# Transformer block with attention, recurrent mixing, memory cross-attention and routed experts

A Trainium2 kernel in Tile, and a series of changes to it. Each change is traced through the code, then its result is given.

One pool `S` of 51 slots of 4 KiB per partition, all under tag `s`, holds nearly every working tile, while PSUM is shared by the tags `b1` (four single banks) and `b2` (two double banks). `Weights` streams 1024-column pieces from DRAM in the order of `pieces`: it loads raw tiles `load_ahead` pieces ahead, splits each into a rounded part `h` on ScalarE and a remainder `l` on VectorE, and hands the pairs out through `take`. `mm3` turns each product into three TensorE matmuls of these parts. Projections go to DRAM (`qk_d`, `v_d`), `head_load` brings them back head by head for attention, and the recurrent branch, cross-attention and routing follow. The expert loop gathers up to 96 tokens per expert, runs `ex_gu`, `ex_at` and `ex_down`, and adds the rows to the output; semaphores derived from the tile accesses order all of it, and a slot returns to the pool after its tile's last accessor.

## The inputs

The reference program's inputs, by name, type and shape:

~~~text
x: float32 [1, 1024, 1024]
mem: float32 [1, 256, 1024]
positions: int32 [1, 1024]
norm_mix: float32 [1, 1024]
w_in: float32 [1, 1024, 7168]
conv_w: float32 [1, 4, 1024]
conv_b: float32 [1, 1024]
lru_wa: float32 [1, 8, 128, 128]
lru_ba: float32 [1, 1024]
lru_wx: float32 [1, 8, 128, 128]
lru_bx: float32 [1, 1024]
lru_lambda: float32 [1, 1024]
w_lru_o: float32 [1, 1024, 1024]
q_norm: float32 [1, 64]
k_norm: float32 [1, 64]
lambda_q1: float32 [1, 64]
lambda_k1: float32 [1, 64]
lambda_q2: float32 [1, 64]
lambda_k2: float32 [1, 64]
subln: float32 [1, 128]
w_attn_o: float32 [1, 1024, 1024]
w_out: float32 [1, 1024, 1024]
norm_cx: float32 [1, 1024]
norm_mem: float32 [1, 1024]
w_cq: float32 [1, 1024, 512]
w_ckv: float32 [1, 1024, 1024]
cq_norm: float32 [1, 128]
ck_norm: float32 [1, 128]
w_co: float32 [1, 512, 1024]
norm_ffn: float32 [1, 1024]
w_group: float32 [1, 1024, 4]
b_group: float32 [1, 4]
w_router: float32 [1, 1024, 32]
b_router: float32 [1, 32]
w_gate_up: float32 [1, 32, 1024, 1024]
w_down: float32 [1, 32, 512, 1024]
~~~

## The kernel

This version passes the check below. Parts that the changes do not touch are left out, as marked.

~~~python
import math
from contextlib import ExitStack
import numpy as np
import concourse.bass as bass
import concourse.tile as tile
from concourse import mybir
from concourse._compat import with_exitstack
from concourse.masks import make_identity
F32 = mybir.dt.float32
F32R = mybir.dt.float32r
BF = mybir.dt.bfloat16
I32 = mybir.dt.int32
AF = mybir.ActivationFunctionType
OP = mybir.AluOpType
AX = mybir.AxisListType
PSUM = bass.MemoryType.PSUM
T = 1024
D = 1024
P = 128
NB = T // P
NH = 8
NE = 32
MT = 256
CAP = 96
EPS = 1e-6
NEG = -1e30
INV_FREQ = [math.exp(float(np.float32(-math.log(500000.0)) * np.float32(i) / np.float32(8))) for i in range(8)]
LAMBDA_INIT = 0.2
C_NMIX, C_NMEM = 0, 8
C_CW = 16
C_CB, C_BA, C_BX, C_LAM = 48, 56, 64, 72
C_QN, C_KN, C_SUB, C_CQ, C_CK, C_BR = 80, 81, 82, 83, 84, 85
NVEC = 86
R_GC, R_GS, R_L = 0, 64, 128
NROW = 384
class Weights:
    def __init__(self, nc, tc, pool, pieces):
        self.nc, self.tc, self.pool, self.pieces = nc, tc, pool, pieces
        self.raw, self.hl, self.h_ins, self.dma = {}, {}, [], []
        self.flying = 0
        self.loaded = self.split = self.used = 0
        self.load_ahead, self.split_ahead = 2, 2
        self.anchor, self.want, self.last, self.floor = None, False, None, None
    def after(self, ins, to, sync=False):
        self.tc.add_manual_dep(
            ins.ins, to.ins.name,
            mybir.DependencyInfo(mybir.DependencyClass.Sync if sync else mybir.DependencyClass.NoSync,
                                 mybir.DependencyReason.DATA),
            reason="bound the run-ahead of the weight stream")
    def load(self):
        while self.loaded < min(len(self.pieces), self.split + self.load_ahead):
            i = self.loaded
            t = self.pool.tile([P, 1024], F32, tag="s", name=f"wraw{i}")
            d = self.nc.sync.dma_start(t, self.pieces[i])
            j = min(i - self.load_ahead, self.split - 1)
            if j >= 0:
                self.after(d, self.h_ins[j])
            if self.floor is not None:
                self.after(d, self.floor)
            self.dma.append(d)
            if self.flying and i >= self.flying:
                self.after(d, self.dma[i - self.flying], sync=True)
            self.raw[i] = t
            self.loaded += 1
    def split_one(self):
        nc, i = self.nc, self.split
        if i >= self.loaded:
            self.load_ahead = max(self.load_ahead, 1)
            self.load()
        raw = self.raw.pop(i)
        h = self.pool.tile([P, 1024], F32R, tag="s", name=f"wh{i}")
        l = self.pool.tile([P, 1024], F32R, tag="s", name=f"wl{i}")
        ins = nc.scalar.activation(h, raw, AF.Copy)
        if self.anchor is not None:
            self.after(ins, self.anchor)
        self.h_ins.append(ins)
        nc.vector.tensor_sub(l, raw, h.bitcast(F32))
        self.hl[i] = (h, l)
        self.split += 1
        self.load()
    def prefetch(self, n):
        self.floor, self.load_ahead = self.last, n
        self.load()
    def seen(self, ins):
        self.last = ins
        if self.want:
            self.anchor, self.want = ins, False
    def tick(self, n=100):
        self.load()
        for _ in range(n):
            if self.split < min(len(self.pieces), self.used + self.split_ahead):
                self.split_one()
    def take(self, n=1):
        while self.split < self.used + n:
            self.split_one()
        r = [self.hl.pop(self.used + j) for j in range(n)]
        self.used += n
        self.want = True
        return r
@with_exitstack
def block_kernel(ctx, tc, a):
    nc = tc.nc
    NS = 51
    cp = ctx.enter_context(tc.tile_pool(name="cp", bufs=1))
    S = ctx.enter_context(tc.tile_pool(name="S", bufs=NS))
    sm = ctx.enter_context(tc.tile_pool(name="sm", bufs=4))
    GB = 0
    pb1 = ctx.enter_context(tc.tile_pool(name="pb1", bufs=4 - GB, space=PSUM))
    if GB:
        pbg = ctx.enter_context(tc.tile_pool(name="pbg", bufs=GB, space=PSUM))
    pb2 = ctx.enter_context(tc.tile_pool(name="pb2", bufs=2, space=PSUM))
    dp = ctx.enter_context(tc.tile_pool(name="dp", bufs=1, space=bass.MemoryType.DRAM))
    V, A, G, E = nc.vector, nc.scalar, nc.gpsimd, nc.tensor
    def slot(name, dt=F32, shape=(P, 1024)):
        return S.tile(list(shape), dt, tag="s", name=name)
    def bank(name, dt=F32, shape=(P, 512)):
        return pb1.tile(list(shape), dt, tag="b1", name=name)
    def bank2(name, dt=F32, shape=(P, 1024)):
        return pb2.tile(list(shape), dt, tag="b2", name=name)
    def f(x):
        return x.bitcast(F32)
    def mm3(out, lh, ll, rh, rl, start, stop):
        W.seen(E.matmul(out, lh, rh, start=start, stop=False))
        E.matmul(out, lh, rl, start=False, stop=False)
        E.matmul(out, ll, rh, start=False, stop=stop)
    pieces = []
    wqk, wv, wcm = a["w_qk"], a["w_v"], a["w_cm"]
    order = [("v", 0), ("qk", 0), ("qk", 1)]
    for i in range(1, 4):
        order += [("qk", 2 * i), ("v", i), ("qk", 2 * i + 1)] if i < 3 else [("qk", 6), ("qk", 7), ("v", 3)]
    for kind, i in order:
        src = wqk if kind == "qk" else wv
        pieces += [src[i, 0], src[i, 1]]
    pieces += [wcm[24 + j] for j in range(8)] + [wcm[16 + j] for j in range(8)]
    EARLY = [1, 4]
    for c in EARLY:
        pieces += [wcm[c], wcm[8 + c]]
    LSEQ = ("I00 I01 I02 G00 X00 G01 I10 I11 X01 G10 X02 I20 X03 I12 G11 G20 X10 I21 I22 X11 X12 G21 "
            "X13 I30 X20 I31 I32 X21 G30 X22 G31 X23 I40 X30 I41 X31 I42 G40 X32 mr G41 X33 I50 X40 "
            "I51 X41 I52 G50 X42 G51 X43 I60 X50 I61 X51 I62 G60 X52 mk G61 X53 I70 X60 I71 X61 s2 "
            "I72 G70 X62 G71 mv o X70 X71 X63 X72 mt X73 ").split()
    for op in LSEQ:
        if op[0] == "I" and op[2] == "0" and int(op[1]) not in EARLY:
            pieces += [wcm[int(op[1])]]
        if op[0] == "G" and op[2] == "0" and int(op[1]) not in EARLY:
            pieces += [wcm[8 + int(op[1])]]
        if op in ("mk", "mv"):
            pieces += [a["w_ckv"][op == "mv", j] for j in range(4)]
    pieces += [a["w_ao"][j] for j in range(8)]
    pieces += [a["w_lo"][j] for j in range(8)]
    for hf in range(2):
        pieces += [a["w_out"][hf, j] for j in range(4)]
    pieces += [a["w_cq"][j] for j in range(4)]
    pieces += [a["w_co"][j] for j in range(4)]
    for e in range(NE + 1):
        if e < NE:
            pieces += [a["w_gu"][e, k * P:(k + 1) * P, :] for k in range(8)]
        if e > 0:
            pieces += [a["w_dn"][e - 1, k * P:(k + 1) * P, :] for k in range(4)]
    W = Weights(nc, tc, S, pieces)
    x_t = []
    for tb in range(NB):
        t = slot(f"x{tb}")
        nc.sync.dma_start(t, a["x"][tb * P:(tb + 1) * P, :])
        x_t.append(t)
        if tb == 3:
            W.load()
    vec = cp.tile([P, NVEC], F32, name="vec")
# ... lines 169 to 172 left out
    posi = cp.tile([P, NB], I32, name="posi")
    nc.gpsimd.dma_start(posi, a["pos"])
    ident = cp.tile([P, P], F32, name="ident")
    make_identity(nc, ident)
    negh = cp.tile([P, 16], F32, name="negh")
    G.memset(negh, -0.5)
    ebase = cp.tile([P, 8], F32, name="ebase")
    G.memset(ebase, math.e)
    ones1 = cp.tile([P, 1], F32, name="ones1")
    G.memset(ones1, 1.0)
    def rstd_of(ss, n, cnt, name):
        t = sm.tile([P, 16], F32, tag="rs0", name=name + "m")
        r = sm.tile([P, 16], F32, tag="rs1", name=name + "r")
        G.tensor_scalar(t[:, :n], ss, 1.0 / cnt, EPS, op0=OP.mult, op1=OP.add)
        G.tensor_tensor(r[:, :n], t[:, :n], negh[:, :n], op=OP.pow)
        return r
    def sumsq(src, name, junk=None):
        junk = slot(name + "j", BF) if junk is None else junk
        ss = sm.tile([P, 16], F32, tag="ss", name=name + "s")
        A.activation(junk, src, AF.Square, accum_out=ss[:, 0:1])
        return ss
    def norm_rows(src, dst, name):
        ss = sumsq(src, name)
        r = rstd_of(ss[:, 0:1], 1, D, name)
        V.tensor_scalar(dst, src, r[:, 0:1], None, op0=OP.mult)
    def transposed(srcs, gain, dst_h, dst_l, name, nk=8):
        n = len(srcs) * P
        for k in range(nk):
            ps = bank(f"{name}p{k}")
            for j, s in enumerate(srcs):
                E.transpose(ps[:, j * P:(j + 1) * P], s[:, k * P:(k + 1) * P], ident)
            h, l = dst_h(k), dst_l(k)
            A.activation(h, ps[:, :n], AF.Copy, scale=gain[:, k:k + 1])
            V.scalar_tensor_tensor(l, ps[:, :n], gain[:, k:k + 1], f(h), op0=OP.mult, op1=OP.subtract)
    for tb in range(4):
# ... lines 208 to 215 left out
    def second_half():
        transposed(x_t[4:8], gmix, lambda k: hH[k][:, 512:], lambda k: hL[k][:, 512:], "t1b")
# ... lines 218 to 221 left out
    for _ in range(5):
        rtmps.append(rowt[:, o_:o_ + 64].rearrange("p (a b) -> p a b", a=NB))
        o_ += 64
    ang, kk, sn, cs, ab = rtmps
# ... lines 226 to 233 left out
    MAGIC = 12582912.0
    V.tensor_scalar(kk, ang, 1.0 / (2 * math.pi), MAGIC, op0=OP.mult, op1=OP.add)
    V.tensor_scalar(kk, kk, MAGIC, None, op0=OP.subtract)
    two_pi = 2 * math.pi
    c1 = math.floor(two_pi * 2 ** 6) / 2 ** 6
    c2 = math.floor((two_pi - c1) * 2 ** 16) / 2 ** 16
    c3 = two_pi - c1 - c2
    for c in (c1, c2, c3):
# ... lines 242 to 247 left out
    A.activation(cs, ab, AF.Sin)
    for src, dst, off in ((cs, ropeC, R_GC), (sn, ropeS, R_GS)):
        for r in range(8):
            V.tensor_tensor(dst[:, :, r * 8:(r + 1) * 8], src,
                            row[:, None, off + r * 8:off + r * 8 + 8].to_broadcast([P, NB, 8]), op=OP.mult)
    for r in range(0, 8, 2):
# ... lines 254 to 258 left out
    neglam = cp.tile([P, 1], F32, name="neglam")
    V.tensor_sub(lam2[:, 4:5], lam2[:, 3:4], lam2[:, 2:3])
    V.tensor_scalar(neglam, lam2[:, 4:5], -LAMBDA_INIT, None, op0=OP.add)
    gq = cp.tile([P, 2], F32, name="gq")
# ... lines 263 to 266 left out
    gsub = cp.tile([P, 1], F32, name="gsub")
    V.tensor_scalar(gsub, vec[:, C_SUB:C_SUB + 1], 1.0 - LAMBDA_INIT, None, op0=OP.mult)
    qk_d = [dp.tile([2, P, T], F32, name=f"qk_d{h}") for h in range(NH)]
    v_d = [dp.tile([2, P, 2, 512], F32, name=f"v_d{i}") for i in range(NH // 2)]
    def split(src, h, l):
        A.activation(h, src, AF.Copy)
        V.tensor_tensor(l, src, f(h), op=OP.subtract)
    def tm_proj(w, half, name):
        ps = bank2(name, F32, (P, 4, 256))
        for j in range(4):
            c = slice((4 * half + j) * P, (4 * half + j) * P + P)
            for k in range(8):
                wh, wl = (x[:, (k % 4) * 256:(k % 4) * 256 + 256] for x in w[k // 4])
                mm3(ps[:, j, :], hH[k][:, c], hL[k][:, c], wh, wl, k == 0, k == 7)
            if j % 2 == 1:
                W.tick()
            if j == 1:
                yield 5.2
        return ps
    def qk_steps(h):
        w = W.take(2)
        out = [slot(f"qk{h}_{i}") for i in range(2)]
        for half in range(2):
            ps = yield from tm_proj(w, half, f"pqk{h}_{half}")
# ... lines 291 to 293 left out
            ss = sm.tile([P, 16], F32, tag="ss", name=f"ssq{h}_{half}")
# ... lines 295 to 309 left out
            for i in range(2):
                pt = bank(f"pT{h}_{half}_{i}")
                for j in range(4):
                    E.transpose(pt[:, j * P:(j + 1) * P], tm[:, j, i * P:(i + 1) * P], ident)
                A.activation(out[i][:, c], pt, AF.Copy, scale=gq[:, i:i + 1])
        for i in range(2):
            nc.sync.dma_start(qk_d[h][i], out[i])
        yield 0
    def v_steps(i):
        w = W.take(2)
        for half in range(2):
            ps = yield from tm_proj(w, half, f"pv{i}_{half}")
            vt = slot(f"v{i}_{half}", F32, (P, 2, 4, 128))
            A.activation(vt, ps.rearrange("p t (m d) -> p m t d", m=2), AF.Copy)
            for m in range(2):
                nc.sync.dma_start(v_d[i][m, :, half, :], vt[:, m].rearrange("p t d -> p (t d)"))
            yield 5.2
    def run(gen):
        for _ in gen:
            pass
    first = v_steps(0)
    next(first)
    next(first)
    second_half()
    del x_t
    run(first)
    NL = 0
    for kind, i in order[1:len(order) - NL]:
        run(qk_steps(i) if kind == "qk" else v_steps(i))
    tg_d = dp.tile([16, P, T], F32, name="tg_d")
    def cm_unit(w, xh, xl, ps_halves):
        wh, wl = w
        for half in range(2):
            c = slice(half * 512, half * 512 + 512)
            for k in range(8):
                kc = slice(k * P, k * P + P)
                mm3(ps_halves[half], wh[:, kc], wl[:, kc], xh[k][:, c], xl[k][:, c], k == 0, k == 7)
    lin_d = dp.tile([2 * len(EARLY), P, T], F32, name="lin_d")
    FG = 4
    def proj_steps(j, fn, scale, dst):
        w = W.take(1)[0]
        t = slot(f"tg{j}")
        for half in range(2):
            ps = pbg.tile([P, 512], F32, tag="bg", name=f"pga{j}_{half}") if GB else bank(f"pga{j}_{half}")
# ... lines 354 to 359 left out
            W.tick()
            A.activation(t[:, c], ps, fn, scale=scale)
            if half == 1:
                nc.sync.dma_start(dst, t)
            yield 0.65 * FG
    oT_d = dp.tile([NH, P, T], F32, name="oT_d")
    qs, kh_, kl_, v_hl = {}, {}, {}, {}
    def head_load(h):
        raw = {}
        for m in range(2):
            r = slice(m * 64, m * 64 + 64)
            for i, x in enumerate("qk"):
                t = raw[i, m] = slot(f"{x}r{h}_{m}")
                nc.sync.dma_start(t[0:64, :], qk_d[h][i, r, :])
                nc.sync.dma_start(t[64:128, :], qk_d[h][i, r, :])
        rv = slot(f"vr{h}", F32, (P, 2, 512))
        nc.sync.dma_start(rv, v_d[h // 2][h % 2])
        yield
        for m in range(2):
            kh_[h, m], kl_[h, m], qs[h, m] = (slot(f"{x}{h}_{m}", F32R) for x in ("kH", "kL", "qS"))
            split(raw.pop((1, m)), kh_[h, m], kl_[h, m])
            yield
            t = raw.pop((0, m))
            A.activation(qs[h, m], t, AF.Copy)
            V.tensor_tensor(qs[h, m][64:128, :], t[64:128, :], f(qs[h, m][64:128, :]), op=OP.subtract)
            del t
            yield
        v_hl[h] = tuple(slot(f"v{x}{h}", F32R, (P, 8, 128)) for x in "HL")
        split(rv.rearrange("p a (t d) -> p (a t) d", d=128), *v_hl[h])
        yield
    CUTS = {1: [256], 2: [256], 3: [384], 4: [512], 5: [512, 256], 6: [512, 256], 7: [512, 384], 8: [512, 512]}
    wtile, wT, po = {}, {}, {}
    st_p = {}
    def scores(h, qb):
        nk = qb + 1
        n = nk * P
        st = sm.tile([P, 6], F32, tag="st", name=f"st{h}_{qb}")
        mx, ls, rl = st[:, 0:2], st[:, 2:4], st[:, 4:6]
        pp, pss = [], []
        pt = slot(f"p{h}_{qb}", F32, (P, 2, 512)) if nk <= 4 else None
        both = bank2(f"pS{h}_{qb}", F32, (P, 2, 512)) if nk <= 4 else None
        for m in range(2):
            ps = both[:, m, :] if nk <= 4 else bank2(f"pS{h}_{qb}_{m}")
            pss.append(ps)
            o = 0
            lhs = qs[h, m][:, qb * P:(qb + 1) * P]
# ... lines 406 to 415 left out
        for m in range(2):
            ps = both[:, m, :] if nk <= 4 else pss[m]
            p = pt[:, m, :] if nk <= 4 else slot(f"p{h}_{qb}_{m}")
            A.activation(p[:, :n], ps[:, :n], AF.Exp, bias=mx[:, m:m + 1], accum_out=ls[:, m:m + 1])
            pp.append(p)
        st_p[h, qb] = (pp, ls, rl)
    def combine(h, qb):
        pp, ls, rl = st_p.pop((h, qb))
        n = (qb + 1) * P
        V.reciprocal(rl, ls)
        V.tensor_scalar(rl[:, 1:2], rl[:, 1:2], neglam, None, op0=OP.mult)
        G.tensor_scalar(pp[1][:, :n], pp[1][:, :n], rl[:, 1:2], 0.0, op0=OP.mult, op1=OP.add)
        V.scalar_tensor_tensor(pp[0][:, :n], pp[0][:, :n], rl[:, 0:1], pp[1][:, :n], op0=OP.mult, op1=OP.add)
        wtile[h, qb] = pp[0]
    def w_transpose(h, g):
        w0, w1 = wtile.pop((h, 2 * g)), wtile.pop((h, 2 * g + 1))
        res = []
        for kp in range(g + 1):
            hl = slot(f"wT{h}_{g}_{kp}", F32R, (P, 2, 2, 256))
            th, tl = hl[:, 0], hl[:, 1]
            ps = bank(f"pw{h}_{g}_{kp}", F32, (P, 2, 256))
            last = kp == g
            if last:
                G.memset(f(th[:, 1, 0:128]), 0.0)
                G.memset(f(tl[:, 1, 0:128]), 0.0)
            for j in range(2):
# ... lines 442 to 452 left out
    def pv(h, g):
        if g % 2 == 0:
            po[h, g // 2] = bank(f"po{h}_{g // 2}")
        out = po[h, g // 2][:, (g % 2) * 256:(g % 2) * 256 + 256]
        vh, vl = v_hl[h]
        tiles = wT.pop((h, g))
        for kb in range(2 * g + 2):
            th, tl = tiles[kb // 2]
            mm3(out, vh[:, kb, :], vl[:, kb, :], th[:, kb % 2, :], tl[:, kb % 2, :], kb == 0, kb == 2 * g + 1)
    nrm = {}
    def norm1(h, half):
        ps = po.pop((h, half))
        t = slot(f"o{h}_{half}", F32, (P, 2, 512))
        o, sq = t[:, 0], t[:, 1]
        A.activation(o, ps, AF.Copy)
        A.activation(sq, ps, AF.Square)
        nrm[h, half] = (o, sq)
    def norm2(h, half):
        o, sq = nrm[h, half]
        pss = bank(f"pss{h}_{half}")
        for j in range(4):
            E.matmul(pss[:, j:j + 1], sq[:, j * P:(j + 1) * P], ones1, start=True, stop=True)
        ss = sm.tile([P, 16], F32, tag="ss", name=f"sso{h}_{half}")
        V.tensor_copy(ss[:, 0:4], pss[:, 0:4])
        r = rstd_of(ss[:, 0:4], 4, 128, f"ro{h}_{half}")
        nrm[h, half] = (o, r)
    def norm3(h, half):
        o, r = nrm.pop((h, half))
        pr = bank(f"pr{h}_{half}")
        for j in range(4):
            E.transpose(pr[:, j * P:(j + 1) * P], r[:, j:j + 1].to_broadcast([P, P]), ident)
        V.scalar_tensor_tensor(o, o, gsub, pr, op0=OP.mult, op1=OP.mult)
        nc.scalar.dma_start(oT_d[h][:, half * 512:half * 512 + 512], o)
    def filler():
        for kind, i in order[len(order) - NL:]:
            yield from qk_steps(i) if kind == "qk" else v_steps(i)
        for j in range(16):
            yield from proj_steps(j, AF.Tanh, 0.5, tg_d[j])
        for j in range(2 * len(EARLY)):
            yield from proj_steps(16 + j, AF.Copy, 1.0, lin_d[j])
# ... lines 493 to 495 left out
    def feed(us):
        quota[0] += us
        while quota[0] > 0 and alive[0]:
            try:
                quota[0] -= next(stream)
            except StopIteration:
                alive[0] = False
    later = []
    def after(n, fn, *args):
        later.append([n, fn, args])
    def advance():
        now = [x for x in later if x[0] <= 0]
        later[:] = [x for x in later if x[0] > 0]
        for x in later:
            x[0] -= 1
        for _, fn, args in now:
            fn(*args)
    def post_T(h, g):
        w_transpose(h, g)
        after(PL, post_pv, h, g)
    def post_pv(h, g):
        pv(h, g)
        if g == 3:
            v_hl.pop(h)
        if g % 2 == 1:
            norm1(h, g // 2)
            after(N2, norm2, h, g // 2)
            after(N2 + 1, norm3, h, g // 2)
    TL, PL, N2 = (0, 1, 1)
    FEEDS = [2.5] + [1.7] * 2 + [1.3] * 5
    FEEDS = FEEDS if isinstance(FEEDS, list) else [FEEDS] * 8
    FQ = [1.2, 1.0, 1.0, 1.0, 1.0, 1.0, 1.0, 1.0]
    FV = [3, 3, 2.5, 4.5, 0.5, 2.5, 2.5, 2.5, 1.3, 2.5, 2.5, 2.5, 3.7, 2.5, 2.5, 1.3,
# ... lines 529 to 535 left out
    HL = (1, 3, 5, 5, 6, 7)
# ... lines 537 to 556 left out
    lv = cp.tile([P, 5, 8], F32, name="lv")
# ... lines 558 to 579 left out
    def memory_rows():
        memT = [[slot(f"mT{i}{p}", F32R, (P, 4, MT)) for i in range(2)] for p in range(2)]
        mrow = []
        for i in range(2):
            t = slot(f"mem{i}")
            nc.sync.dma_start(t, a["mem"][i * P:(i + 1) * P, :])
            norm_rows(t, t, f"nm{i}")
            mrow.append(t)
        transposed(mrow, vec[:, C_NMEM:C_NMEM + 8], lambda k: memT[0][k // 4][:, k % 4, :],
                   lambda k: memT[1][k // 4][:, k % 4, :], "tm")
        return memT
    K1 = math.sqrt(2.0 / math.pi)
    zr, lru = [], {}
    def lru_proj(c, i, name):
        if c in EARLY:
            t = slot(name)
            nc.sync.dma_start(t, lin_d[2 * EARLY.index(c) + i])
            return t
        ps = bank2(name)
        cm_unit(W.take()[0], hH, hL, [ps[:, 0:512], ps[:, 512:]])
        return ps
# ... lines 601 to 618 left out
    def lru_gate(c):
        ps = lru_proj(c, 1, f"pgt{c}")
        gl = slot(f"gl{c}")
        A.activation(gl, ps, AF.Square)
        G.tensor_scalar(gl, gl, 0.044715, 1.0, op0=OP.mult, op1=OP.add)
        zr.append(gl)
        W.tick()
        yield
        V.tensor_tensor(gl, gl, ps, op=OP.mult)
        A.activation(gl, gl, AF.Tanh, scale=K1)
        V.scalar_tensor_tensor(gl, gl, 1.0, ps, op0=OP.add, op1=OP.mult)
        yield
# ... lines 631 to 655 left out
    def memory_keys():
        w = W.take(4)
        ktm = slot("ktm", F32, (P, 2, 512))
        for i in range(2):
# ... lines 660 to 667 left out
            ss = sm.tile([P, 16], F32, tag="ss", name=f"ssm{i}")
# ... lines 669 to 700 left out
    OS = 2
# ... lines 702 to 768 left out
    HN = 2
    h3_d = dp.tile([T, D], F32, name="h3_d")
# ... lines 771 to 773 left out
    gcq = cp.tile([P, 1], F32, name="gcq")
# ... lines 775 to 779 left out
    V.tensor_tensor(wrs[:, :, 36:72], wr, f(wrs[:, :, 0:36]), op=OP.subtract)
    def row_norm(src, gain, name):
        t = slot(f"t{name}")
        ss = sumsq(src, name, t)
        r = rstd_of(ss[:, 0:1], 1, D, name)
        V.scalar_tensor_tensor(t, src, r[:, 0:1], gain, op0=OP.mult, op1=OP.mult)
        return t
    def pair_T(src, kp, name):
        ps = bank(name, F32, (P, 2, 256))
        for kk_ in range(2):
            k = 2 * kp + kk_
            for j in range(2):
                E.transpose(ps[:, kk_, j * P:(j + 1) * P], src[j][:, k * P:(k + 1) * P], ident)
        t = slot(name + "s", F32R, (P, 2, 2, 256))
        split(ps, t[:, 0], t[:, 1])
        return t
    hc, cq, cqT, cqr, pe_, om, h3 = {}, {}, {}, {}, {}, {}, {}
    def st_A(g):
        xn = [row_norm(x1[tb], gncx, f"n2_{tb}") for tb in (2 * g, 2 * g + 1)]
        hc[g] = [pair_T(xn, kp, f"phc{g}_{kp}") for kp in range(4)]
    def st_P(tb):
# ... lines 801 to 810 left out
        ss = sm.tile([P, 16], F32, tag="ss", name=f"ssc{tb}")
# ... lines 812 to 816 left out
    def st_T(tb):
        qt = cq.pop(tb)
        pt = bank(f"pcqT{tb}")
        for hh in range(4):
            E.transpose(pt[:, hh * P:(hh + 1) * P], qt[:, 0, hh * P:(hh + 1) * P], ident)
        qT = slot(f"cqT{tb}", F32R, (P, 2, 512))
        A.activation(qT[:, 0], pt, AF.Copy, scale=gcq)
        V.scalar_tensor_tensor(qT[:, 1], pt, gcq, f(qT[:, 0]), op0=OP.mult, op1=OP.subtract)
        cqT[tb] = qT
    def st_S(tb):
# ... lines 827 to 831 left out
        mx = sm.tile([P, 8], F32, tag="mmx", name=f"mmx{tb}")
        V.tensor_reduce(mx[:, 0:4], pS, axis=AX.X, op=OP.max, negate=True)
        V.tensor_tensor(mx[:, 4:8], mx[:, 0:4], r[:, 0:4], op=OP.mult)
        ls = sm.tile([P, 8], F32, tag="mls", name=f"mls{tb}")
# ... lines 836 to 843 left out
    def st_O(g, heads):
        for hh in heads:
            ps = bank(f"ppT{g}_{hh}", F32, (P, 2, 256))
            for kb in range(2):
                for j in range(2):
                    E.transpose(ps[:, kb, j * P:(j + 1) * P], pe_[2 * g + j][:, hh, kb * P:(kb + 1) * P], ident)
            t = slot(f"pT{g}_{hh}", F32R, (P, 2, 2, 256))
            split(ps, t[:, 0], t[:, 1])
            pmT[g, hh] = t
        pe_done[g] = pe_done.get(g, 0) + len(heads)
        if pe_done[g] == 4:
            del pe_[2 * g], pe_[2 * g + 1]
    def st_M(g, hp):
        ps = bank(f"pmo{g}_{hp}", F32, (P, 2, 256))
        for i in range(2):
            hh = 2 * hp + i
            t = pmT.pop((g, hh))
            vc = slice(hh * P, hh * P + P)
            for kb in range(2):
                mm3(ps[:, i, :], mvH[:, kb, vc], mvL[:, kb, vc], t[:, 0, kb, :], t[:, 1, kb, :], kb == 0, kb == 1)
        t = slot(f"om{g}_{hp}", F32R, (P, 2, 2, 256))
        split(ps, t[:, 0], t[:, 1])
        om.setdefault(g, {})[hp] = t
# ... lines 867 to 881 left out
    def st_N(tb, ps):
        x, t = x1[tb], slot(f"n3_{tb}")
        ss = sm.tile([P, 16], F32, tag="ss", name=f"n3_{tb}s")
# ... lines 885 to 890 left out
        if n == 2:
            m, r = (sm.tile([P, 16], F32, tag=f"rs{i}", name=f"n3_{tb}r{i}") for i in range(2))
# ... lines 893 to 903 left out
    def st_R(tb):
        src = h3.pop(tb)
        c = slice((tb % 2) * P, (tb % 2) * P + P)
        for kq in range(2):
            ps = bank(f"ph3T{tb}_{kq}", F32, (P, 4, P))
            for kk_ in range(4):
                k = 4 * kq + kk_
                E.transpose(ps[:, kk_, :], src[:, k * P:(k + 1) * P], ident)
            if tb % 2 == 0:
                h3T[tb // 2, kq] = [slot(f"h3T{tb}_{kq}_{i}", F32R, (P, 4, 256)) for i in range(2)]
            t = h3T[tb // 2, kq]
            split(ps, t[0][:, :, c], t[1][:, :, c])
    def st_L(g):
        pl = bank(f"plog{g}", F32, (P, 256))[0:72]
        for k in range(8):
            t = h3T[g, k // 4]
            for i in range(2):
                W.last = E.matmul(pl, wrs[:, k, :], t[i][:, k % 4, :], start=k + i == 0, stop=k + i == 8)
            if k % 4 == 3:
                del h3T[g, k // 4]
        lgT[g] = slot(f"lgT{g}", F32, (P, 256))[0:72]
        A.activation(lgT[g], pl, AF.Identity, bias=vec[0:72, C_BR:C_BR + 1])
    def st_l(g):
        src = lgT.pop(g)
        pt = bank(f"plgT{g}", F32, (P, 2, 36))
        for j in range(2):
            W.last = E.matmul(pt[:, j, :], src[:, j * P:(j + 1) * P], id2, start=True, stop=True)
        V.tensor_copy(lg[:, 2 * g:2 * g + 2, :], pt)
    rpool = {}
    def rt(name, *shape, dt=F32):
        n = math.prod(shape)
        if dt not in rpool or rpool[dt][1] + n > 1024:
            rpool[dt] = [slot(name, dt), 0]
        t, o = rpool[dt]
        rpool[dt][1] = o + n
        v = t[:, o:o + n]
        if len(shape) > 1:
            names = "abcd"[:len(shape)]
            v = v.rearrange(f"p ({' '.join(names)}) -> p {' '.join(names)}", **dict(zip(names, shape)))
        return v
# ... lines 944 to 951 left out
    tri = cp.tile([P, 128], BF, name="tri")
    V.tensor_scalar(tri, jp, 0.0, None, op0=OP.is_gt)
    del jp
    onesb = cp.tile([P, 128], BF, name="onesb")
    V.memset(onesb, 1.0)
    ohf = rt("ohf", 2, NB, 32)
    mb = cp.tile([P, NB, 32], BF, name="mb")
# ... lines 959 to 961 left out
    ewh = sm.tile([P, 2, NB], F32R, name="ewh", bufs=1)
# ... lines 963 to 965 left out
    def st_route(b0, n2):
        bs = slice(b0, b0 + n2)
        tmp = slot(f"route{b0}")
        off = [0]
        def tt(*shape):
            n = math.prod(shape)
            v = tmp[:, off[0]:off[0] + n]
            off[0] += n
            names = "abcd"[:len(shape)]
            return v.rearrange(f"p ({' '.join(names)}) -> p {' '.join(names)}", **dict(zip(names, shape)))
        def b3(ap, n):
            return ap[:, :, None].to_broadcast([P, n2, n])
        def first_hot(v, mxv, n):
            e, mn = tt(n2, n), tt(n2)
            iv = im99[:, None, 0:n].to_broadcast([P, n2, n])
            V.tensor_tensor(e, v, b3(mxv, n), op=OP.is_equal)
            V.tensor_tensor(e, e, iv, op=OP.mult)
            V.tensor_reduce(mn, e, axis=AX.X, op=OP.min)
            V.tensor_tensor(e, iv, b3(mn, n), op=OP.is_equal)
            return e
# ... lines 986 to 1006 left out
        yield
        prk = bank(f"prk{b0}", F32, (P, n2, 32))
        for t in range(b0):
            E.matmul(prk, onesb, mb[:, t:t + 1, :].to_broadcast([P, n2, 32]), start=t == 0, stop=False)
# ... lines 1011 to 1024 left out
        va = rt(f"vals{b0}", 2, n2, 3, 32, dt=F32R)
        oh = rt(f"ohs{b0}", 2, n2, CAP, dt=F32R)
        def value(i, c):
            V.tensor_tensor(va[:, :, :, i, :], ohf[:, :, bs], c[:, :, bs, None].to_broadcast([P, 2, n2, 32]),
                            op=OP.mult)
# ... lines 1030 to 1034 left out
        for k in range(2):
            V.tensor_tensor(oh[:, k], slots[:, None, :].to_broadcast([P, n2, CAP]),
                            rk[:, k, bs, None].to_broadcast([P, n2, CAP]), op=OP.is_equal)
        value(1, f(ewh))
        value(2, ewl)
        coded.append([(oh[:, k, t, :], va[:, k, t]) for k in range(2) for t in range(n2)])
        yield
    AS = [3,7]
    x1 = []
    for tb in range(NB):
        t = slot(f"x1_{tb}")
        nc.sync.dma_start(t, a["x"][tb * P:(tb + 1) * P, :])
        x1.append(t)
    for hf in range(2):
        w = W.take(4)
        for tb in range(NB):
            ps = bank(f"pwo{hf}_{tb}")
            c = slice(tb * P, tb * P + P)
            for k in range(8):
                kc = slice((k % 2) * 512, (k % 2) * 512 + 512)
                mm3(ps, mH[k][:, c], mL[k][:, c], w[k // 2][0][:, kc], w[k // 2][1][:, kc], k == 0, k == 7)
            oc = slice(hf * 512, hf * 512 + 512)
            V.tensor_tensor(x1[tb][:, oc], x1[tb][:, oc], ps, op=OP.add)
            W.tick()
            if hf == 1 and tb in AS:
                st_A(AS.index(tb))
    del mH, mL, w
    wcq, wco = W.take(4), None
    NG_ = NB // 2
    PF = 12,20,28,36,41
    SEQ = ("P0 T0 P1 T1 S0 S1 P2 P3 O00 O01 O02 T2 O03 T3 M00 M01 C0 A2 S2 S3 N0 C1 N1 P4 O10 O11 P5 "
           "O12 O13 T5 M10 M11 T4 A3 S5 R0 C2 R1 L0 S4 l0 r0 C3 N2 N3 P6 O20 O21 P7 T6 O22 O23 M21 f0 "
           "f1 T7 S6 M20 q0 R2 S7 R3 O30 L1 C4 O32 N4 l1 r1 R4 O33 O31 C5 N5 f2 M31 M30 f3 C6 N6 R5 "
           "L2 C7 N7 R6 f4 l2 R7 q1 L3 l3 r2 q2 ")
    done = set()
    routes = [st_route(0, 2), st_route(2, 2), st_route(4, 4)]
    pco = {}
    for op in SEQ.split():
        kind, n = op[0], int(op[1])
        if kind == "P":
            st_P(n)
            if n == NB - 1:
                wcq = None
        elif kind == "T":
            st_T(n)
        elif kind == "S":
            st_S(n)
        elif kind == "A":
# ... lines 1083 to 1087 left out
        elif kind == "C":
            if wco is None:
                wco = W.take(4)
                W.split_ahead = 0
            pco[n] = st_C(n)
            if n % 2 == 1 and n - 1 in done or n % 2 == 0 and n + 1 in done:
# ... lines 1094 to 1106 left out
        elif kind == "f":
            W.prefetch(PF[n])
        else:
            last = W.last
            next(routes[n])
    del wco, gffn, gncx, mkH, mkL, mvH, mvL, om, pco
    def b3(ap, n):
        return ap[:, :, None].to_broadcast([P, NB, n])
    pTi, pTw = bank("pTi", F32, (P, 32))[0:CAP], bank("pTw", F32, (P, 2, 32))[0:CAP]
    todo = [(x, w) for g in coded[:-1] for w in (0, 1) for x in g] + [(x, w) for w in (0, 1) for x in coded[-1]]
    for n, ((o, v), w) in enumerate(todo):
        W.last = E.matmul(pTw if w else pTi, o, v[:, 1:3, :] if w else v[:, 0, :], start=n in (0, len(coded[0])),
                          stop=n in (len(todo) - 1, len(todo) - 1 - len(coded[-1])))
        if n == 0:
            W.after(W.last, last)
    del coded
    def table(code, parts, w_, ix):
        V.tensor_scalar(ix, code, 2.0 * T, None, op0=OP.add)
        V.tensor_copy(w_, parts[:, 0])
        V.tensor_tensor(w_, w_, parts[:, 1], op=OP.add)
    wts = cp.tile([P, 32], F32, name="wts")[0:CAP]
    idx = cp.tile([P, 32], I32, name="idx")[0:CAP]
    table(pTi, pTw, wts, idx)
    xe = slot("xe")[0:CAP]
    G.memset(xe, 0.0)
    def gather(xe, tok):
        G.indirect_dma_start(out=xe, out_offset=None, in_=h3_d[:, :],
                             in_offset=bass.IndirectOffsetOnAxis(ap=tok, axis=0),
                             bounds_check=T - 1, oob_is_err=False)
    def ex_prep(n, xe):
        xh, xl = slot(f"xeh{n}", F32R, (P, 8, P))[:, :, 0:CAP], slot(f"xel{n}", F32R, (P, 8, P))[:, :, 0:CAP]
        for hf in range(2):
            ps = bank(f"pxe{n}_{hf}", F32, (P, 4, P))[:, :, 0:CAP]
            for k in range(4):
                kk_ = hf * 4 + k
                W.after(E.transpose(ps[:, k, :], xe[:, kk_ * P:(kk_ + 1) * P], ident[0:CAP, 0:CAP]), W.last)
            with tc.high_priority(offset=300):
                split(ps, xh[:, hf * 4:hf * 4 + 4, :], xl[:, hf * 4:hf * 4 + 4, :])
        return xh, xl
    def ex_gu(n, x, take, mid):
        pgu = bank2(f"pgu{n}")[0:CAP]
        for k in range(8):
            wh, wl = take()
            for hf in range(2):
                c = slice(hf * 512, hf * 512 + 512)
                mm3(pgu[:, c], x[0][:, k, :], x[1][:, k, :], wh[:, c], wl[:, c], k == 0, k == 7)
            mid(k)
        th = slot(f"th{n}", F32, (P, 512))[0:CAP]
        with tc.high_priority(offset=300):
            A.activation(th, pgu[:, 0:512], AF.Silu)
            V.tensor_tensor(th, th, pgu[:, 512:], op=OP.mult)
        return th
    def ex_at(n, th):
        pa = bank(f"pa{n}", F32, (P, 4, P))[:, :, 0:CAP]
        for k in range(4):
            E.transpose(pa[:, k, :], th[:, k * P:(k + 1) * P], ident[0:CAP, 0:CAP])
        ah = slot(f"ah{n}", F32R, (P, 2, 4, P))[:, :, :, 0:CAP]
        with tc.high_priority(offset=300):
            split(pa, ah[:, 0], ah[:, 1])
        return ah
    def ex_down(n, ah, take, wcol, dest, mid=lambda k: None):
        py = [bank(f"py{n}_{hf}")[0:CAP] for hf in range(2)]
        for k in range(4):
            mid(k)
            wh, wl = take()
            for hf in range(2):
                c = slice(hf * 512, hf * 512 + 512)
                mm3(py[hf], ah[:, 0, k, :], ah[:, 1, k, :], wh[:, c], wl[:, c], k == 0, k == 3)
        y = slot(f"y{n}")[0:CAP]
        with tc.high_priority(offset=300):
            for hf in range(2):
                A.activation(y[:, hf * 512:hf * 512 + 512], py[hf], AF.Copy, scale=wcol)
        G.indirect_dma_start(out=a["out"][:, :], out_offset=bass.IndirectOffsetOnAxis(ap=dest, axis=0),
                             in_=y, in_offset=None, bounds_check=T - 1, oob_is_err=False, compute_op=OP.add)
    def take_static():
        r = W.take()[0]
        W.tick()
        return r
    W.flying = 4
    W.split_ahead, W.load_ahead = 3,37
    gather(xe, idx[:, 0:1])
    nblk, xend, xst, one32 = (lgf[:, i * 32:(i + 1) * 32] for i in range(4))
    nmi = cp.tile([P, 1], I32, name="nmi")
    def more_blocks():
        pcn = bank("pcnt", F32, (P, 32))
        for t in range(NB):
            m = E.matmul(pcn, onesb, mb[:, t, :], start=t == 0, stop=t == NB - 1)
            if t == 0:
                W.after(m, W.last)
        V.tensor_scalar(nblk, pcn, float(CAP), None, op0=OP.is_gt)
        for j in range(2, (T - 1) // CAP + 1):
            V.scalar_tensor_tensor(nblk, pcn, float(CAP * j), nblk, op0=OP.is_gt, op1=OP.add)
        V.memset(one32, 1.0)
        V.tensor_tensor_scan(xend, one32, nblk, 0.0, op0=OP.mult, op1=OP.add)
        V.tensor_tensor(xst, xend, nblk, op=OP.subtract)
        V.tensor_copy(nmi, xend[:, 31:32])
    for _ in range(4):
        W.split_one()
    x = [ex_prep("0", xe)]
    gather(xe, idx[:, 1:2])
    th, ah = None, None
    LK = 2
    def last_at(k):
        if k == LK:
            ahs.append(ex_at(str(NE - 1), ths.pop(0)))
    for e in range(NE + 1):
        def mid(k):
            if k == 2 and e > 0:
                ahs.append(ex_at(str(e - 1), ths.pop(0)))
            if k == 4 and e + 1 < NE:
                xs_.append(ex_prep(str(e + 1), xe))
                if e + 2 < NE:
                    gather(xe, idx[:, e + 2:e + 3])
        if e == 0:
            ths, ahs, xs_ = [], [], x
        if e < NE:
            ths.append(ex_gu(str(e), xs_.pop(0), take_static, mid))
        if e > 0:
            ex_down(str(e - 1), ahs.pop(0), take_static, wts[:, e - 1:e], idx[:, e - 1:e],
                    last_at if e == NE - 1 else lambda k: None)
        if e == 1:
            more_blocks()
    bno, eb, xs1 = rt("bno", 1), rt("eb", 4), rt("xs1", 1)
    ebi = cp.tile([P, 1], I32, name="ebi")
    V.memset(bno, 0.0)
    n_more = nc.values_load(nmi[0:1, 0:1], min_val=0, max_val=2 * T // CAP)
    with tc.For_i(0, n_more, 1):
        ohe, tmp = rt("ohe", 32), rt("otmp", 32)
# ... lines 1235 to 1241 left out
        V.tensor_scalar(eb[:, 2:3], eb[:, 0:1], bno, -1.0, op0=OP.subtract, op1=OP.add)
        V.tensor_scalar(eb[:, 2:3], eb[:, 2:3], float(CAP), None, op0=OP.mult)
        V.tensor_scalar(bno, bno, 1.0, None, op0=OP.add)
        pr_, mt = rt("opr", 2, NB, 32), rt("omt", 2, NB)
# ... lines 1246 to 1254 left out
        V.tensor_copy(v4[:, :, :, 3], ewl)
        pt = bank("pTabx", F32, (P, 4))[0:CAP]
        for k in range(2):
            o = slot(f"ohx{k}", F32R, (P, NB, P))[:, :, 0:CAP]
            V.tensor_tensor(o, slots[:, None, :].to_broadcast([P, NB, CAP]), b3(mt[:, k], CAP), op=OP.is_equal)
            for t in range(NB):
                E.matmul(pt, o[:, t, :], v4[:, k, t, :], start=k + t == 0, stop=k * NB + t == 15)
        wx = rt("wx", 1)[0:CAP]
        idxx = cp.tile([P, 1], I32, name="idxx")[0:CAP]
        table(pt[:, 0:1], pt[:, 1:3].rearrange("p (a b) -> p a b", b=1), wx, idxx)
        G.memset(xe, 0.0)
        gather(xe, idxx)
        er = nc.values_load(ebi[0:1, 0:1], engines=[mybir.EngineType.SP], min_val=0, max_val=NE - 1)
        srcs = [("w_gu", k) for k in range(8)] + [("w_dn", k) for k in range(4)]
        ring = [(slot(f"xr{i}"), slot(f"xh{i}", F32R), slot(f"xl{i}", F32R)) for i in range(3)]
        def take_dyn():
            nm, k = srcs.pop(0)
            raw, h, l = ring[len(srcs) % 3]
            nc.sync.dma_start(raw, a[nm][bass.ds(er, 1), k * P:(k + 1) * P, :].rearrange("o p d -> (o p) d"))
            split(raw, h, l)
            return h, l
        th = ex_gu("x", ex_prep("x", xe), take_dyn, lambda k: None)
        ex_down("x", ex_at("x", th), take_dyn, wx, idxx)
def _layout(i):
    import numpy as np
    g = {k: np.asarray(v) for k, v in i.items()}
    w = g["w_in"][0]
    def cm(m):
        n = m.shape[1] // 128
        return np.ascontiguousarray(m.reshape(8, 128, n, 128).transpose(2, 1, 0, 3)).reshape(n, 128, 1024)
    def tm(m, c):
        kk, n, r = m.shape[0] // 128, m.shape[1] // c, 1024 // c
        x = m.reshape(kk // r, r, 128, n, c).transpose(3, 0, 2, 1, 4)
        return np.ascontiguousarray(x).reshape(n, kk // r, 128, 1024)
    def col(v):
        return v.reshape(-1, 128).T
    lru_in, gate, q, k, v, g_lru, g_attn = np.split(w, 7, axis=1)
    qk = np.stack([q.reshape(1024, 8, 128), k.reshape(1024, 8, 128)], axis=2).reshape(1024, 2048)
    vec = np.concatenate([
        col(g["norm_mix"][0]), col(g["norm_mem"][0]), col(g["conv_w"][0].reshape(-1)),
        col(g["conv_b"][0]), col(g["lru_ba"][0]), col(g["lru_bx"][0]), col(g["lru_lambda"][0]),
        np.tile(g["q_norm"][0], 2)[:, None], np.tile(g["k_norm"][0], 2)[:, None],
# ... lines 1297 to 1314 left out
def kernel(**inputs):
# ... lines 1316 to 1319 left out
    for name, v in _layout(inputs).items():
        arrays[f"in_{name}"] = v
        aps[name] = nc.dram_tensor(f"in_{name}", v.shape, mybir.dt.from_np(v.dtype), kind="ExternalInput").ap()
    aps["out"] = nc.dram_tensor("out", (T, D), F32, kind="ExternalOutput").ap()
# ... lines 1324 to 1328 left out
~~~

## The check

Each version is built for the chip and then run in the instruction-level simulator with its race detector on. The run must end, and the outputs must be finite and agree with the reference within bounds. A version can fail by a data race (a PSUM bank conflict among them), a semaphore race, a deadlock, NaN or inf, wrong values, a read of memory that it has not written, or a refusal by the build. The simulator fills memory that was never written with NaN and refuses most reads of bytes that still belong to an earlier tile. Tile gives a tile its slot at its first write; tiles of one tag take their slots in the order in which the code first writes them, while other ready work may be reordered; a deadlock over slots is found when the kernel is built.

## Change 1, to the kernel above

~~~diff
--- before.py
+++ after.py
@@ -51,12 +51,19 @@
         while self.loaded < min(len(self.pieces), self.split + self.load_ahead):
             i = self.loaded
             t = self.pool.tile([P, 1024], F32, tag="s", name=f"wraw{i}")
-            d = self.nc.sync.dma_start(t, self.pieces[i])
+            src = self.pieces[i]
             j = min(i - self.load_ahead, self.split - 1)
-            if j >= 0:
-                self.after(d, self.h_ins[j])
-            if self.floor is not None:
-                self.after(d, self.floor)
+            if len(src.shape) == 2:
+                todo = [(t, src)]
+            else:
+                to = t.rearrange("p (k h c) -> p k h c", k=2, h=2)
+                todo = [(to[:, k], src[k]) for k in range(2)]
+            for to, src in todo:
+                d = self.nc.sync.dma_start(to, src)
+                if j >= 0:
+                    self.after(d, self.h_ins[j])
+                if self.floor is not None:
+                    self.after(d, self.floor)
             self.dma.append(d)
             if self.flying and i >= self.flying:
                 self.after(d, self.dma[i - self.flying], sync=True)
@@ -125,12 +132,12 @@
         E.matmul(out, ll, rh, start=False, stop=stop)
     pieces = []
     wqk, wv, wcm = a["w_qk"], a["w_v"], a["w_cm"]
-    order = [("v", 0), ("qk", 0), ("qk", 1)]
-    for i in range(1, 4):
-        order += [("qk", 2 * i), ("v", i), ("qk", 2 * i + 1)] if i < 3 else [("qk", 6), ("qk", 7), ("v", 3)]
+    order = [("v", 0), ("qk", 0), ("qk", 1), ("qk", 2), ("qk", 3), ("v", 1)]
     for kind, i in order:
         src = wqk if kind == "qk" else wv
-        pieces += [src[i, 0], src[i, 1]]
+        for j in range(4):
+            c = slice((j % 2) * 512, (j % 2) * 512 + 512)
+            pieces.append(src[2 * i:2 * i + 2, j // 2, :, c].rearrange("h p (k c) -> k p h c", k=2))
     pieces += [wcm[24 + j] for j in range(8)] + [wcm[16 + j] for j in range(8)]
     EARLY = [1, 4]
     for c in EARLY:
@@ -327,6 +334,7 @@
     def run(gen):
         for _ in gen:
             pass
+    W.split_ahead = 4
     first = v_steps(0)
     next(first)
     next(first)
~~~

The change loads four-dimensional weight pieces with two DMAs each, shortens `order` to six entries that each push four pieces covering two units, and sets `W.split_ahead` to 4 before the projections. Two things are to be checked: whether the pieces `qk_steps` and `v_steps` take match, in count and layout, what `tm_proj` slices, and whether every `qk_d` and `v_d` tile that `head_load` reads has been written.

Each of the six `order` entries pushes four pieces, 24 in all, while `qk_steps` and `v_steps` still call `w = W.take(2)`, 12 in all. A piece lays its 1024 columns out as (k, h, c): two row blocks, two units, 256 columns. `tm_proj` reads the columns at `(k % 4) * 256` of `w[k // 4]` as row block `k` of one unit, so for `k` = 1 it gets row block 0 of the other unit. The products are wrong but finite, and every `take` after the projections is 12 pieces out of step.

`qk_d` has `NH` = 8 tiles and `v_d` has 4. `qk_steps(h)` alone writes `qk_d[h]`, and `v_steps(i)` alone writes `v_d[i]`. The list calls them for `h` = 0 to 3 and `i` = 0, 1, and `NL = 0` leaves `filler` no entry of `order`.

So `qk_d[4]` to `qk_d[7]` have no writer. `head_load(4)` copies `qk_d[4][i, r, :]`, which is still NaN. This is met first, because the misplaced weights give numbers that only the final comparison can reject.

Verdict: it produces NaN or inf.

Result: the version produced NaN or inf.

~~~text
NonfiniteError: qk_d4_320 has 65536 nan elements, 100%
~~~

## Change 2, to the kernel above

~~~diff
--- before.py
+++ after.py
@@ -1061,7 +1061,7 @@
     del mH, mL, w
     wcq, wco = W.take(4), None
     NG_ = NB // 2
-    PF = 12,20,28,36,41
+    PF = 12,20,28,36,38
     SEQ = ("P0 T0 P1 T1 S0 S1 P2 P3 O00 O01 O02 T2 O03 T3 M00 M01 C0 A2 S2 S3 N0 C1 N1 P4 O10 O11 P5 "
            "O12 O13 T5 M10 M11 T4 A3 S5 R0 C2 R1 L0 S4 l0 r0 C3 N2 N3 P6 O20 O21 P7 T6 O22 O23 M21 f0 "
            "f1 T7 S6 M20 q0 R2 S7 R3 O30 L1 C4 O32 N4 l1 r1 R4 O33 O31 C5 N5 f2 M31 M30 f3 C6 N6 R5 "
@@ -1133,18 +1133,25 @@
         G.indirect_dma_start(out=xe, out_offset=None, in_=h3_d[:, :],
                              in_offset=bass.IndirectOffsetOnAxis(ap=tok, axis=0),
                              bounds_check=T - 1, oob_is_err=False)
+    xparts = [[slot(f"xe{x}{i}", F32R, (P, 8, P)) for x in "hl"] for i in range(2)]
+    aparts = [slot(f"ah{i}", F32R, (P, 2, 4, P)) for i in range(2)]
+    for t in xparts[0] + xparts[1]:
+        G.memset(f(t[:, :, CAP:P]), 0.0)
+    for t in aparts:
+        G.memset(f(t[:, :, :, CAP:P]), 0.0)
     def ex_prep(n, xe):
-        xh, xl = slot(f"xeh{n}", F32R, (P, 8, P))[:, :, 0:CAP], slot(f"xel{n}", F32R, (P, 8, P))[:, :, 0:CAP]
+        xh, xl = xparts[0]
+        xparts.reverse()
         for hf in range(2):
             ps = bank(f"pxe{n}_{hf}", F32, (P, 4, P))[:, :, 0:CAP]
             for k in range(4):
                 kk_ = hf * 4 + k
                 W.after(E.transpose(ps[:, k, :], xe[:, kk_ * P:(kk_ + 1) * P], ident[0:CAP, 0:CAP]), W.last)
             with tc.high_priority(offset=300):
-                split(ps, xh[:, hf * 4:hf * 4 + 4, :], xl[:, hf * 4:hf * 4 + 4, :])
+                split(ps, xh[:, hf * 4:hf * 4 + 4, 0:CAP], xl[:, hf * 4:hf * 4 + 4, 0:CAP])
         return xh, xl
     def ex_gu(n, x, take, mid):
-        pgu = bank2(f"pgu{n}")[0:CAP]
+        pgu = bank2(f"pgu{n}")
         for k in range(8):
             wh, wl = take()
             for hf in range(2):
@@ -1153,19 +1160,20 @@
             mid(k)
         th = slot(f"th{n}", F32, (P, 512))[0:CAP]
         with tc.high_priority(offset=300):
-            A.activation(th, pgu[:, 0:512], AF.Silu)
-            V.tensor_tensor(th, th, pgu[:, 512:], op=OP.mult)
+            A.activation(th, pgu[0:CAP, 0:512], AF.Silu)
+            V.tensor_tensor(th, th, pgu[0:CAP, 512:], op=OP.mult)
         return th
     def ex_at(n, th):
         pa = bank(f"pa{n}", F32, (P, 4, P))[:, :, 0:CAP]
         for k in range(4):
             E.transpose(pa[:, k, :], th[:, k * P:(k + 1) * P], ident[0:CAP, 0:CAP])
-        ah = slot(f"ah{n}", F32R, (P, 2, 4, P))[:, :, :, 0:CAP]
+        ah = aparts[0]
+        aparts.reverse()
         with tc.high_priority(offset=300):
-            split(pa, ah[:, 0], ah[:, 1])
+            split(pa, ah[:, 0, :, 0:CAP], ah[:, 1, :, 0:CAP])
         return ah
     def ex_down(n, ah, take, wcol, dest, mid=lambda k: None):
-        py = [bank(f"py{n}_{hf}")[0:CAP] for hf in range(2)]
+        py = [bank(f"py{n}_{hf}") for hf in range(2)]
         for k in range(4):
             mid(k)
             wh, wl = take()
@@ -1175,7 +1183,7 @@
         y = slot(f"y{n}")[0:CAP]
         with tc.high_priority(offset=300):
             for hf in range(2):
-                A.activation(y[:, hf * 512:hf * 512 + 512], py[hf], AF.Copy, scale=wcol)
+                A.activation(y[:, hf * 512:hf * 512 + 512], py[hf][0:CAP], AF.Copy, scale=wcol)
         G.indirect_dma_start(out=a["out"][:, :], out_offset=bass.IndirectOffsetOnAxis(ap=dest, axis=0),
                              in_=y, in_offset=None, bounds_check=T - 1, oob_is_err=False, compute_op=OP.add)
     def take_static():
@@ -1183,7 +1191,7 @@
         W.tick()
         return r
     W.flying = 4
-    W.split_ahead, W.load_ahead = 3,37
+    W.split_ahead, W.load_ahead = 3,34
     gather(xe, idx[:, 0:1])
     nblk, xend, xst, one32 = (lgf[:, i * 32:(i + 1) * 32] for i in range(4))
     nmi = cp.tile([P, 1], I32, name="nmi")
~~~

The change keeps the expert operands in alternating long-lived tiles with zeroed padding, runs those matmuls 128 rows wide, and lowers the last `PF` entry to 38 and the final `load_ahead` to 34. Two things are to be checked: whether `xparts`, `aparts`, the prefetched pieces and the first splits fit in the `NS` slots, and whether each reuse of `xparts` and `aparts` leaves columns `CAP:P` zero and earlier reads intact.

The pieces before the experts number 96, so the last `PF` entry, 38, leaves raw pieces 96 to 133. With `xe`, four `xparts`, two `aparts` and the two open `rpool` tiles that is 38 + 9 = 47, and the first split's `h` and `l` make 49 of 51. By the fourth split the count is 35 raws + 8 + 9 = 52, so one `l` waits. The matmuls of `ex_gu("0")` at `k` = 0 need only piece 96's pair, the `xparts` tiles already placed and PSUM; they run and free two slots. No load intervenes, since 100 + 34 = 134 is loaded already. Later 34 raws, three pairs and these 9 make 49, which leaves two slots for `th` and `y`; a split that finds no slot free waits for the oldest pair's matmuls, which need none.

The memsets clear columns 96 to 127, and every `split` writes `0:CAP`, so the padding stays zero and readers take rows `0:CAP` of `pgu` and `py`. `ex_prep` for expert e + 1 runs inside `ex_gu` of e and fills the pair e is not reading. `aparts` alternates likewise, and the tracked write-after-read dependency holds each rewrite behind the earlier matmuls.

Verdict: it passes the check.

Result: the version passed the check.

## Change 3, on top of change 2

~~~diff
--- before.py
+++ after.py
@@ -1061,7 +1061,7 @@
     del mH, mL, w
     wcq, wco = W.take(4), None
     NG_ = NB // 2
-    PF = 12,20,28,36,38
+    PF = 12,20,28,36,41
     SEQ = ("P0 T0 P1 T1 S0 S1 P2 P3 O00 O01 O02 T2 O03 T3 M00 M01 C0 A2 S2 S3 N0 C1 N1 P4 O10 O11 P5 "
            "O12 O13 T5 M10 M11 T4 A3 S5 R0 C2 R1 L0 S4 l0 r0 C3 N2 N3 P6 O20 O21 P7 T6 O22 O23 M21 f0 "
            "f1 T7 S6 M20 q0 R2 S7 R3 O30 L1 C4 O32 N4 l1 r1 R4 O33 O31 C5 N5 f2 M31 M30 f3 C6 N6 R5 "
@@ -1167,13 +1167,12 @@
         pa = bank(f"pa{n}", F32, (P, 4, P))[:, :, 0:CAP]
         for k in range(4):
             E.transpose(pa[:, k, :], th[:, k * P:(k + 1) * P], ident[0:CAP, 0:CAP])
-        ah = aparts[0]
-        aparts.reverse()
+        ah = slot(f"ah{n}", F32R, (P, 2, 4, P))[:, :, :, 0:CAP]
         with tc.high_priority(offset=300):
-            split(pa, ah[:, 0, :, 0:CAP], ah[:, 1, :, 0:CAP])
+            split(pa, ah[:, 0], ah[:, 1])
         return ah
     def ex_down(n, ah, take, wcol, dest, mid=lambda k: None):
-        py = [bank(f"py{n}_{hf}") for hf in range(2)]
+        py = [bank(f"py{n}_{hf}")[0:CAP] for hf in range(2)]
         for k in range(4):
             mid(k)
             wh, wl = take()
@@ -1191,7 +1190,7 @@
         W.tick()
         return r
     W.flying = 4
-    W.split_ahead, W.load_ahead = 3,34
+    W.split_ahead, W.load_ahead = 3,37
     gather(xe, idx[:, 0:1])
     nblk, xend, xst, one32 = (lgf[:, i * 32:(i + 1) * 32] for i in range(4))
     nmi = cp.tile([P, 1], I32, name="nmi")
~~~

The change returns `ex_at` to a fresh tile per call and `py` to `CAP` rows, leaves `aparts` allocated and zeroed, and restores 41 in `PF` and 37 in `load_ahead`. Two things are to be checked: whether the prefetched pieces, `xparts`, `aparts` and the first splits can obtain their `NS` slots in first-write order, and whether `ah`, `py` and the full-width `pgu` agree in shape with their readers.

The two `aparts` tiles now have one accessor each, their `G.memset`. A tile's release depends on its accessors alone, so both slots return after the memset, although the list stays alive. Still held are 41 raws (pieces 96 to 136), `xe`, four `xparts` and the two open `rpool` tiles: 48. The first split's `h` and `l` make 50 of 51. The third split reaches 39 + 6 + 7 = 52, so its `l` waits for piece 96's pair. The matmuls that read this pair need only placed `xparts` and PSUM, so they run and free it. Later 37 raws, three pairs and those 7 make 50. When `th` finds `ah` in the last slot, `ex_down`'s matmuls on the first of the three pairs already split need no slot, so they run and free two; `y` is served the same way by the next `ex_gu`.

`ah` is cut to 96 columns, so each matmul in `ex_down` gives 96 rows, which `py` sliced `[0:CAP]` takes and `py[hf][0:CAP]` reads whole. `xparts` keeps 128 columns with zeroed padding, which matches the 128-row `pgu`; its readers take `0:CAP`.

Verdict: it passes the check.

Result: the version passed the check.
